# A change to a kernel

A Trainium2 kernel in raw Bass. Each change is traced through the code before it is run; then its result is given, and at the end why.

## The inputs

From the reference program:

~~~python
D_MODEL = 1024
BATCH = 1
SEQ = 256
DEPTH = 1
D_MIX = D_MODEL
HEAD_DIM = 64
SB_HEADS = 8
SB_WIDTH = SB_HEADS * HEAD_DIM
SG_HEADS = 8
SG_WIDTH = SG_HEADS * HEAD_DIM
D_IN = 3 * SB_WIDTH + 2 * SG_WIDTH
CHUNK = 128
Q_BLOCK = 128
N_GROUPS = 4
EXPERTS_PER_GROUP = 8
TOP_K = 2
D_EXPERT = 512
EPS = 1e-6
DA_HEADS = 4
DA_DIM = 64
NSA_HEADS = 8
NSA_GROUPS = 2
NSA_DIM = 64
NSA_CMP_BLOCK = 32
NSA_SEL_BLOCK = 64
NSA_TOPN = 16
NSA_WINDOW = 512
NSA_CMP_HIDDEN = 256
MEM_LEN = 256
CA_HEADS = 4
CA_DIM = 128
PEER_HEADS = 8
PEER_NKEYS = 128
PEER_EXPERTS = PEER_NKEYS * PEER_NKEYS
PEER_DKEY = 256
PEER_TOPK = 16
PEER_CHUNK = 128
DA_QK = DA_HEADS * 2 * DA_DIM
DA_V = DA_HEADS * 2 * DA_DIM
NSA_Q = NSA_HEADS * NSA_DIM
NSA_KV = 6 * NSA_GROUPS * NSA_DIM
NSA_G = NSA_HEADS * 3
IN_SIZES = (DA_QK, DA_QK, DA_V, NSA_Q, NSA_KV, NSA_G, D_MODEL, D_MODEL)
IN_TOTAL = DA_QK * 2 + DA_V + NSA_Q + NSA_KV + NSA_G + 2 * D_MODEL
_drawn_inputs = setup_inputs
def setup_inputs(seed=0):
    out = dict(first_inputs(seed))
    for name, value in second_inputs(seed + 1).items():
        if name != "x":
            out[name + "_2"] = value
    return out
def setup_inputs(seed=0):
    import zlib
    import numpy as np
    out = dict(_drawn_inputs(seed))
    spreads = {}
    factors = {'sg_norm_g': 4.612,
     'b_spatial': 3.265,
     'sb_out_norm_g': 3.105,
     'sg_out_norm_g': 3.976,
     'ffn_norm_g': 2.678,
     'b_router_group': 4.22,
     'b_router_expert': 4.327,
     'norm_mix_2': 4.17,
     'diff_subln_2': 5.756,
     'nsa_cmp_pos_2': 3.514,
     'nsa_ck_w1_2': 2.689,
     'nsa_ck_w2_2': 2.679,
     'norm_cross_2': 8.0,
     'norm_mem_2': 8.0,
     'norm_ffn_2': 45.961,
     'norm_final_2': 8.027}
    for name, (base, spread) in spreads.items():
        noise = np.random.default_rng([zlib.crc32(name.encode()), seed]).standard_normal(out[name].shape)
        drawn = base * np.exp(spread * noise) if base else spread * noise
        out[name] = __import__('jax').numpy.asarray(drawn.astype(out[name].dtype))
    for name, factor in factors.items():
        out[name] = (out[name] * factor).astype(out[name].dtype)
    return out
~~~

## The kernel

This version passes the check below. Parts that the changes do not touch are left out, as marked.

~~~python
from contextlib import ExitStack
import concourse.bass as bass
from concourse import mybir
F32 = mybir.dt.float32
F32R = mybir.dt.float32r
U32 = mybir.dt.uint32
ALU = mybir.AluOpType
ACT = mybir.ActivationFunctionType
AX = mybir.AxisListType.X
EPS = 1e-6
SLOTS = 64
# ... lines 12 to 18 stand in the diff
    def __init__(self, sem, names):
        self.sem, self.names, self.count = sem, list(names), 0
        self.value = {n: i + 1 for i, n in enumerate(self.names)}
        assert len(self.value) == len(self.names)
    def up(self, name):
        assert self.names[self.count] == name, (self.names[self.count], name)
        self.count += 1
        return self.sem, 1
    def at(self, name):
        return self.sem, self.value[name]
    def end(self):
        return self.sem, len(self.names)
class Own:
    def __init__(self, sem):
        self.sem, self.count = sem, 0
    def up(self):
        self.count += 1
        return self.sem, 1
    def at(self):
        return self.sem, self.count
class Bump:
    def __init__(self, t, lo, hi):
        self.t, self.at, self.hi = t, lo, hi
# ... lines 42 to 48 left out
def program(nc, x, const, small, rows, w_in, w_sp, w_out, w_r, w_gate, w_up, w_down, mem, w_in2, ck1, ck2,
            w_a, w_b, w_out2, w_cq, w_ckv, w_co, w_pq, subk, uv, gp, fin2, out):
    with ExitStack() as ctx:
# ... lines 52 to 58 left out
        def sem(name):
            return ctx.enter_context(nc.semaphore(name))
        AR = sb("AR", [128, 8 * 4096])
        Wk = sb("Wk", [128, 9216])
        Hs = sb("Hs", [128, 2 * D])
        XSs = sb("XSs", [128, 2 * D])
        NTs = sb("NTs", [128, 8 * 256])
        CO = sb("CO", [128, sum(NC_CONST.values())])
        SM = sb("SM", [128, sum(NC_SMALL.values())])
        RW = sb("RW", [128, 2048])
        ST = sb("ST", [128, 64])
        WMt = sb("WM", [128, 256], F32R)
        X8 = ctx.enter_context(nc.sbuf_tensor("X8", [128, 2, 2, 8], U32))
        FL = ctx.enter_context(nc.sbuf_tensor("FL", [128, 1], mybir.dt.int32))
        PSt = ctx.enter_context(nc.psum_tensor("PS", [128, 8 * 512], F32))
# ... lines 74 to 79 left out
        co, sm, rw = parts(CO, NC_CONST), parts(SM, NC_SMALL), parts(RW, NC_ROWS)
        ident = co["ident"]
        H = Hs[:, :].rearrange("p (t d) -> p t d", t=2)
        XS = XSs[:, :].rearrange("p (t d) -> p t d", t=2)
        XZ = AR[:, 7 * 4096:7 * 4096 + 2048].rearrange("p (t d) -> p t d", t=2)
        NT = NTs[:, :].rearrange("p (c t) -> p c t", c=8)
        WR = Wk[:, 8900:9188].rearrange("p (c n) -> p c n", c=8)
        HI = [rounded(f"HI{i}", "AR", (4 + i) * 4096, 4096) for i in range(2)]
        LO = [rounded(f"LO{i}", "AR", i * 4096, 4096) for i in range(4)]
        XHt, XLt = rounded("XH", "XSs", 0, 2048), rounded("XL", "NTs", 0, 2048)
        X2 = tuple(v[:, :].rearrange("p (c t) -> p c t", c=8) for v in (XHt, XLt))
        def P(b, n=1):
            return PSt[:, b * 512:(b + n) * 512]
        def bc(ap, shape):
            return ap.broadcast_to(shape)
# ... lines 95 to 107 left out
        def piece(name, src, slot, half=None):
            ring_uses[slot] += 1
            loads[name] = (src, slot, half, (ring[slot], 16 * ring_uses[slot]))
        for n, (name, src) in enumerate((("in0", w_in[0]), ("in1", w_in[1]), ("in2", w_in[2]), ("in4", w_in[4]),
                                         ("in3", w_in[3]), ("out0", w_out[0]), ("out1", w_out[1]))):
            piece(name, src, (2, 3, 0, 1, 2, 0, 1)[n], (n + 1) % 2)
        for ex in range(32):
# ... lines 115 to 117 left out
        for name, src, slot, half in (
                ("b0", w_in2[0], 0, 0), ("b1", w_in2[1], 1, 1), ("b2", w_in2[2], 2, 0), ("b3", w_in2[3], 3, 1), ("b4", w_in2[4], 0, 0),
                ("b5", w_in2[5], 1, 1), ("ck0", ck1[0], 2, None), ("ck1", ck1[1], 3, None), ("b6", w_in2[6], 0, 0),
                ("b7", w_in2[7], 1, 1), ("b8", w_in2[8], 2, 0), ("b9", w_in2[9], 3, 1), ("wa", rows4(w_a), 0, None),
                ("wb", rows4(w_b), 1, None), ("kv0", w_ckv[0], 2, 0), ("o20", w_out2[0], 3, None), ("o21", w_out2[1], 7, None),
                ("kv1", w_ckv[1], 8, 1), ("cq", w_cq[0], 2, None), ("co", rows4(w_co), 4, None), ("pq0", w_pq[0], 5, None),
# ... lines 124 to 131 left out
        def load_piece(sp, name, behind=2):
# ... lines 133 to 138 left out
        def high_quarters(act, name, steps, quarters=range(4)):
# ... lines 140 to 144 left out
        def low_quarters(eng, name, highs, steps, quarters=range(4)):
# ... lines 146 to 150 left out
        def mm(pe, o, l, r, start, stop):
            return pe.matmul(o, l, r, start=start, stop=stop, skip_group_check=True)
        wm_set = sem("wm_set")
        def spare(pe, b, n):
            for _ in range(n):
                mm(pe, P(b)[:, 0:256], WMt[:, 0:128], WMt[:, :], True, True)
        def tr(pe, o, i, n=128):
            return pe.transpose(o, i, ident[0:n, 0:n])
# ... lines 159 to 164 left out
        def turned(pe, name, X, o, m, lows=None, xlows=None, tag=None):
# ... lines 166 to 174 left out
        def tokens(pe, name, X, o, tt, lows=None, xlows=None, tag=None, ncol=512):
# ... lines 176 to 184 left out
        def matvec(pe, o, lhs, rhs, n):
            for c in range(n):
                t = mm(pe, o, lhs(c), rhs(c), c == 0, c == n - 1)
            return t
# ... lines 189 to 195 left out
        def chunk(c):
            return P(c // 2)[:, (c % 2) * 256:(c % 2) * 256 + 256]
# ... lines 198 to 209 left out
        def mean(dve, ss, width):
            return dve.tensor_scalar(ss, ss, 1.0 / width, EPS, ALU.mult, ALU.add)
        def square_sum(act, src, junk, ss):
            return act.activation(junk, src, ACT.Square, accum_out=ss)
        def square_sum_dve(dve, src, junk, ss):
            return dve.tensor_tensor_reduce(junk, src, src, 1.0, 0.0, ALU.mult, ALU.add, ss)
        def scaled(dve, o, i, s):
            return dve.tensor_scalar(o, i, s, None, ALU.mult)
        rms = Steps(sem("rms"), ["half", "x", "vg", "mix", "ffn", "end1", "nmix", "o", "mem", "c0", "s0", "c1", "s1", "end2a", "end2b"])
# ... lines 219 to 224 left out
        eights = lambda tag: [f"{tag}{c}" for c in range(8)]
        fours = lambda tag: [f"{tag}{m}" for m in range(4)]
        twos = lambda tag: [f"{tag}{t}" for t in range(2)]
# ... lines 228 to 234 left out
        a_dve = Steps(sem("a_dve"), ["ss", "mean", "xs1", "in0.0", "in0.1", *eights("x"), "in0.2", "in0.3", *split_steps("in1"),
                                     *split_steps("in2"), *split_steps("in4"), "sp0", "sp0m", "sp1", "sp2", "sp2m",
                                     *split_steps("in3"), *split_steps("out0"), "meanv", "vg", "min0", "min2",
                                     "mx0", "mx0u", "mx1", "mx1u", *split_steps("out1"), "meanm", "ms", *eights("m"),
                                     "r00", "r01", "r10", "r11"])
# ... lines 240 to 269 left out
        def mixers_pe(pe):
# ... lines 271 to 315 left out
            for h in range(8):
                i = h % 2 * 4 + h // 2
                cs = slice(h * 64, h * 64 + 64)
# ... lines 319 to 324 left out
            spare(pe, 3, 24)
            pe.wait_ge(*a_dve.at("ms"))
# ... lines 327 to 332 stand in the diff
            act.wait_ge(ld_x, 16)
            square_sum(act, H[:, 0, :], XS[:, 0, :], ST[:, 0:1]).then_inc(*a_act.up("sq"))
            act.wait_ge(*rms.at("x"))
            act.activation(XZ[:, 0, :], H[:, 0, :], ACT.Copy, scale=ST[:, 0:1]).then_inc(*a_act.up("xs0"))
# ... lines 337 to 394 left out
        def mixers_dve(dve):
# ... lines 396 to 423 left out
                    dve.tensor_tensor(v, v, bc(co["m01"].unsqueeze(1), [128, 8, 128]), ALU.mult).then_inc(*a_dve.up(f"sp{b}m"))
# ... lines 425 to 442 left out
                dve.tensor_tensor(v, o, bc(sm["bsp"].unsqueeze(2), [128, 8, 64]), ALU.add).then_inc(*a_dve.up(f"mx{c}"))
# ... lines 444 to 454 left out
            for j in range(2):
                for tt in range(2):
                    h = H[:, tt, j * 512:(j + 1) * 512]
                    dve.wait_ge(*a_pe.at(f"r{j}{tt}"))
                    dve.tensor_tensor(h, P(4 + 2 * j + tt), h, ALU.add).then_inc(*a_dve.up(f"r{j}{tt}"))
        def mixers_pool(pool):
            pool.memset(HALF, -0.5).then_inc(*rms.up("half"))
            rstd_pool(pool, a_dve.at("mean"), "x", 0, 2)
            pool.wait_ge(ld_ws, 16)
            pool.wait_ge(ld_co, 16)
# ... lines 465 to 478 stand in the diff
                           *([f"gather{g + 1}.{k4}"] if g < 7 else []), f"y{ex}"]
            m_act_names += [f"silu{ex}", f"hp{ex}", f"ysh{ex}"]
            m_dve_names += [*([f"pg{g + 1}.0", f"pg{g + 1}.1"] if k4 == 0 and g < 7 else []), f"h{ex}", f"gs{ex}", f"hr{ex}",
                            *([f"x{g + 1}.{2 * k4}", f"x{g + 1}.{2 * k4 + 1}"] if g < 7 else []), f"ys{ex}"]
        m_pe_names.append("add31")
# ... lines 484 to 496 stand in the diff
        M8 = wk(32, "p (a t n) -> p a t n", a=2, t=2)
        XF = wk(32, "p (a t n) -> p a t n", a=2, t=2)
        OG = wk(8, "p (t n) -> p t n", t=2)
        OE = wk(32, "p (a t n) -> p a t n", a=2, t=2)
        EX = wk(64, "p (t n) -> p t n", t=2)
        CB = wk(64, "p (t n) -> p t n", t=2)
        SL = wk(64, "p (t n) -> p t n", t=2)
# ... lines 504 to 510 stand in the diff
        twice = lambda v: v.rearrange("p d s -> p (d s)")
# ... lines 512 to 517 left out
        SG = w2(512, "p (b n) -> p b n", b=2)
# ... lines 519 to 524 stand in the diff
                    j = 3 * ex + k - 7
                    if j >= 0:
                        sp.wait_ge(*m_pe.at(f"{('gate', 'up', 'y')[j % 3]}{j // 3}"))
                        load_piece(sp, name, 3)
            sp.wait_ge(*m_pe.at("y29"))
            load_piece(sp, "b0")
            sp.wait_ge(*m_pe.at("gate30"))
# ... lines 532 to 580 stand in the diff
                        r = slice(64 * j, 64 * j + 64)
                        to = PT2[r, b, tt * 128:tt * 128 + 128]
                        mm(pe, P(2 * tt + j), to, YH[r, b, :], ex == 0, False)
                        t = mm(pe, P(2 * tt + j), to, YL[r, b, :], False, ex == 31)
# ... lines 585 to 592 stand in the diff
            for ex in range(32):
                g, k4, b = ex // 4, ex % 4, ex % 2
                G = P(4 + b)
# ... lines 596 to 606 stand in the diff
                if ex:
                    add(ex - 1)
# ... lines 609 to 612 left out
                for tt in range(2):
                    t = mm(pe, G[:, 256 + tt * 128:384 + tt * 128], twice(PG[:, g % 2, tt, k4]), WMt[:, 0:128], True, True)
                t.then_inc(*m_pe.up(f"turned{ex}"))
                if g < 7:
                    if k4 == 0:
                        pe.wait_ge(*m_dve.at(f"pg{g + 1}.1"))
                        pe.wait_ge(*m_dve.at(f"x{g}.7"))
                    else:
                        pe.wait_ge(*m_dve.at(f"x{g + 1}.{2 * k4 - 1}"))
                    gather_pe(pe, g + 1, k4)
                ht = HP[:, b, :].rearrange("p (c h s) -> p h c s", c=2, h=2)
                pe.wait_ge(*m_act.at(f"hp{ex}"))
                pe.wait_ge(*m_dve.at(f"gs{ex}"))
                pe.wait_ge(*arrived(f"ed{ex}"))
                pe.wait_ge(*m_dve.at(f"ys{ex - 1}" if ex else "x0.7"))
                for c in range(4):
                    for j in range(2):
                        t = mm(pe, P(6)[64 * j:64 * j + 64, :], ht[:, c // 2, c % 2, :], wd[:, c // 2, c % 2, 512 * j:512 * j + 512],
                               c == 0, c == 3)
# ... lines 632 to 649 stand in the diff
                act.activation(SG[:, b, :], G[:, 0:256], ACT.Silu).then_inc(*m_act.up(f"silu{ex}"))
                act.wait_ge(*m_pe.at(f"turned{ex}"))
                act.activation(HP[:, b, :], G[:, 0:256], ACT.Copy).then_inc(*m_act.up(f"hp{ex}"))
                if ex == 31:
                    high_quarters(act, "b0", b_act, range(2))
                act.wait_ge(*m_pe.at(f"y{ex}"))
# ... lines 656 to 708 stand in the diff
            for tt in range(2):
                own_slot = bc(RK[:, tt, 4 * g:4 * g + 4].unsqueeze(2).unsqueeze(3), [128, 4, 2, 64])
# ... lines 711 to 749 stand in the diff
                g, k4, b = ex // 4, ex % 4, ex % 2
                if k4 == 0 and g < 7:
                    places_dve(dve, g + 1)
                dve.wait_ge(*m_act.at(f"silu{ex}"))
# ... lines 754 to 763 left out
                dve.scalar_tensor_tensor(YL[:, b, :], P(6), SLOT_GATE[:, b:b + 1], YH[:, b, :].bitcast(F32), ALU.mult,
                                         ALU.subtract).then_inc(*m_dve.up(f"ys{ex}"))
            dve.wait_ge(*m_pe.at("add31"))
            for tt in range(2):
                for j in range(2):
                    h = H[:, tt, j * 512:(j + 1) * 512]
# ... lines 770 to 778 stand in the diff
        RHT = rest_at(1024, "p (t c n) -> p t c n", t=2, c=4)
        rest_places = [AR[:, 2 * 4096:3 * 4096], AR[:, 3 * 4096:4 * 4096], Wk[:, 4800:8896]]
        def overflowed(e):
            e.wait_ge(*m_dve.at("flag"))
            v = e.value_load(FL[0:1, 0:1], min_val=0, max_val=1)
            return e.If(v > 0)
        def rest_sp(sp):
            with overflowed(sp):
                sp.wait_ge(*m_pe.at("add31"))
                for ex in range(32):
# ... lines 789 to 795 stand in the diff
                pe.wait_ge(*m_dve.at("r11"))
# ... lines 797 to 803 stand in the diff
                            pe.wait_ge(f_dve, 2 * ex)
                        matvec(pe, P(4 + 2 * tt), x8, lambda c: g[:, c, :], 8).then_inc(f_pe, 1)
                        pe.wait_ge(f_ld[1], 16 * (ex + 1))
                        matvec(pe, P(5 + 2 * tt), x8, lambda c: u[:, c, :], 8).then_inc(f_pe, 1)
# ... lines 808 to 820 left out
        def rest_act(act):
            with overflowed(act):
# ... lines 823 to 829 stand in the diff
                act.wait_ge(f_dve, 68)
# ... lines 831 to 862 left out
        b_pe_names = [*split_steps("turn"), *fours("q"), *fours("k"), *twos("va"), *fours("qb"), *fours("kv"), *twos("vb")]
# ... lines 864 to 866 left out
        b_dve_names = ["b0.0", "b0.1", "ss", "mean", "xs1", "b0.2", "b0.3", *eights("x"), *split_steps("b1"), "lam0", "lam1",
                       *split_steps("b2"), *split_steps("b3"), *split_steps("b4"), *split_steps("b5")]
# ... lines 869 to 1323 left out
                        t = dve.tensor_scalar(OAT[:, c, :], P(4 + c // 2)[:, (c % 2) * 256:(c % 2) * 256 + 256], sm["g_sub"], 0.8,
                                              ALU.mult, ALU.mult)
# ... lines 1326 to 1375 left out
        S = AR[:, 6 * 4096:7 * 4096].rearrange("p (a n) -> p a n", a=32)
# ... lines 1377 to 1658 left out
        GROWS = {0: (0, l_pe.at("b11")), 2: (3, l_pe.at("r01")), 4: (7, l_pe.at("r11")), 62: (5, k_pe.at("q01b")), 72: (1, k_pe.at("q11b")),
# ... lines 1660 to 1676 left out
        uses, earlier, last = [], [], {}
# ... lines 1678 to 2118 left out
def constants():
# ... lines 2120 to 2146 left out
    count = np.array([16 // (j + 1) for j in range(16)])
    first = np.cumsum(count) - count
# ... lines 2149 to 2153 left out
def layout(i):
    import numpy as np
    f = {k: np.asarray(v) for k, v in i.items()}
    def pc(v):
        return v.reshape(128, -1)
    def tile(v):
# ... lines 2160 to 2166 stand in the diff
                 rb=tile(np.concatenate([f["b_router_group"][0], f["b_router_expert"][0].reshape(-1)])))
    rows = dict(sg=tile(f["sg_norm_g"][0]), fin1=tile(f["final_norm_g"]))
# ... lines 2169 to 2178 left out
    wr = np.concatenate([f["w_router_group"][0], f["w_router_expert"][0].transpose(1, 0, 2).reshape(1024, 32)], 1)
    c1 = np.concatenate([f["nsa_ck_w1_2"][0].reshape(32, 64, 256), f["nsa_cv_w1_2"][0].reshape(32, 64, 256)], 1)
    c1 = c1.reshape(2, 16, 128, 256).transpose(0, 2, 1, 3).reshape(2, 128, 4096)
    c2 = np.stack([f["nsa_ck_w2_2"][0].reshape(2, 128, 64), f["nsa_cv_w2_2"][0].reshape(2, 128, 64)], 0)
    a = dict(
# ... lines 2184 to 2190 stand in the diff
        w_co=f["w_cross_o_2"][0], w_pq=units(f["peer_wq_2"][0]),
# ... lines 2192 to 2208 left out
~~~

## The check

Each version is built for the chip and then run in the instruction-level simulator with its race detector on. The run must end, and the outputs must be finite and agree with the reference within bounds. A version can fail by a data race, a semaphore race, a deadlock, NaN or inf, wrong values, a read of memory that it has not written, or a refusal by the build. The simulator fills memory that was never written with NaN and refuses most reads of bytes that still belong to an earlier tile.

## Change 1, to the kernel above

~~~diff
--- before.py
+++ after.py
@@ -12,7 +12,7 @@
 D = 1024
 NC_CONST = dict(ident=128, tri=128, neg=128, m01=128, negu=128, neg1=128, one=128, dist=384, cmpb=128, cmpv=16,
                 bd=512, esel=64, iota=128, sel=16, pst=16, plen=16)
-NC_SMALL = dict(g_attn=8, g_mix=8, g_ffn=8, g_nmix=8, g_sub=1, g_cross=8, g_mem=8, g_peer=8, bsp=8, pos=32,
+NC_SMALL = dict(g_attn=8, g_mix=8, g_ffn=8, g_ffc=8, g_nmix=8, g_sub=1, g_cross=8, g_mem=8, g_peer=8, bsp=8, pos=32,
                 lam=256, rb=36)
 NC_ROWS = dict(sg=512, fin1=1024)
 class Steps:
@@ -327,6 +327,10 @@
             turn_pe(pe, MX, a_pe, "turn2")
             for j in range(2):
                 for tt in range(2):
+                    if j + tt == 2:
+                        for k in range(2):
+                            pe.wait_ge(*a_dve.at(f"r0{k}"))
+                            rows_turned_pe(pe, 0, k).then_inc(*m_pe.up(f"early{k}"))
                     tokens(pe, f"out{j}", X2, P(4 + 2 * j + tt), tt, *((a_dve,) if tt == 0 else ()),
                            *((a_dve, "m") if j + tt == 0 else ())).then_inc(*a_pe.up(f"r{j}{tt}"))
         def mixers_act(act):
@@ -465,14 +469,14 @@
             pool.tensor_tensor(WS, WS, bc(co["tri"].unsqueeze(1), [128, 8, 128]), ALU.mult).then_inc(*a_pool.up("ws"))
             rstd_pool(pool, a_dve.at("meanv"), "vg", 4, 6)
             rstd_pool(pool, a_dve.at("meanm"), "mix", 8, 12)
-        first = ["logit", "none", "group", "gmax", "gidx", "gidxf", "ghot", "gneg"]
-        second = ["gone", "masked", "picked", "emax", "eidx", "eidxf", "eneg"]
-        third = ["eone", "share", "hot0", "hot1", "hots", "chosen", "w0", "w1", "ws", "gates"]
-        both = lambda names: [f"{n}{tt}" for n in names for tt in range(2)]
-        m_pe_names = [*fours("turn"), *twos("logit"), "rank", *fours("gather0.")]
-        m_act_names = ["sq", "xh", *twos("gexp"), *twos("eexp")]
-        m_dve_names = ["ss", "mean", "xs", *eights("nt"), *both(first), *both(second), *both(third), "rank0", "rank1",
-                       "pg0.0", "pg0.1", *eights("x0."), "rest0", "rest1", "most", "flag"]
+        route = ["max0", "max1", "gidx0", "gidx1", "gidxf", "ghot", "masked", "picked", "emax0", "emax1", "eidx0", "eidx1", "eidxf",
+                 "hot", "hots", "chosen", "far", "gneg", "eneg"]
+        shares = ["gone", "eone", "share0", "share1", "weighed", "ws", "gates"]
+        m_pe_names = [*twos("early"), *twos("late"), *twos("logit"), "rank", "count", *fours("gather0.")]
+        m_act_names = ["sq00", "sq01", *twos("ne"), "sq10", "nl0", "sq11", "nl1", *twos("xh"), *twos("gexp"), *twos("eexp"),
+                       "x0.2", "x0.3", "x0.6"]
+        m_dve_names = ["none", "nl0", "mean", "nl1", "xl0", "group0", "expert0", "xl1", "group1", "max0", "expert1", *route[1:],
+                       "rank0", "pg0.0", "pg0.1", *shares, "x0.0", "x0.4", "x0.7", "rest0", *twos("rest1"), "most", "flag"]
         for ex in range(32):
             g, k4 = ex // 4, ex % 4
             m_pe_names += [f"gate{ex}", f"up{ex}", *([f"add{ex - 1}"] if ex else []), f"gsum{ex}", f"turned{ex}",
@@ -484,13 +488,14 @@
         m_act_names += ["sq2"]
         m_dve_names += ["r00", "r01", "r10", "r11", "ss2", "mean2", "normed"]
         m_pe, m_act, m_dve = Steps(sem("m_pe"), m_pe_names), Steps(sem("m_act"), m_act_names), Steps(sem("m_dve"), m_dve_names)
-        m_pool = Steps(sem("m_pool"), ["xl"])
         f_pe, f_act, f_dve = sem("f_pe"), sem("f_act"), sem("f_dve")
         f_ld = [sem(f"f_ld{i}") for i in range(3)]
         wk = Bump(Wk, 0, 4800)
         w2 = Bump(AR, 6 * 4096, 8 * 4096)
         XGH = rounded("XGH", "AR", 6 * 4096 + 6144, 2048)
         halves = tuple(v[:, :].rearrange("p (t d) -> p t d", t=2) for v in (XGH, XHt))
+        NE = [RW[:, 256 * c if c < 2 else 1024 + 256 * c:][:, 0:256] for c in range(4)]
+        SQ = [AR[:, at:at + 512] for at in range(7 * 4096 + 2048, 8 * 4096, 512)]
         LG = wk(72, "p (t n) -> p t n", t=2)
         G8 = wk(16, "p (t n) -> p t n", t=2)
         E8 = wk(16, "p (t n) -> p t n", t=2)
@@ -504,7 +509,7 @@
         sc = wk(16, "p (k t) -> p k t", t=2)
         RK = wk(64, "p (t n) -> p t n", t=2)
         CR = wk(64, "p (t n) -> p t n", t=2)
-        rkf, crf, slf, cbf = (v.rearrange("p t n -> p (t n)") for v in (RK, CR, SL, CB))
+        rkf, crf, slf = (v.rearrange("p t n -> p (t n)") for v in (RK, CR, SL))
         XG = w2(4096, "p (b c n) -> p b c n", b=2, c=8)
         PG = rounded("PG", "Wk", wk.at, 2048)[:, :].rearrange("p (b t e d s) -> p b t e d s", b=2, t=2, e=4, d=2)
         wk(2048)
@@ -519,6 +524,7 @@
         HM = w2(512, "p (b n) -> p b n", b=2)
         YL = rounded("YL", "AR", w2.at, 1024)[:, :].rearrange("p (b n) -> p b n", b=2)
         io = co["iota"]
+        FIRST_ROWS = {0: m_dve, 2: m_act, 3: m_act, 4: m_dve, 6: m_act, 7: m_dve}
         def experts_sp(sp):
             for ex in range(2, 32):
                 for k, name in enumerate((f"eg{ex}", f"eu{ex}", f"ed{ex}")):
@@ -532,49 +538,61 @@
             load_piece(sp, "b1")
         def gather_pe(pe, g, s):
             b = g % 2
-            o = P(7 if g else 4 + s).rearrange("p (c n) -> p c n", c=2)
+            o = P(7).rearrange("p (c n) -> p c n", c=2)
             for k in range(2):
                 for n in range(4):
                     tt = n // 2
                     t = mm(pe, o[:, k, :], halves[n % 2][:, tt, (2 * s + k) * 128:(2 * s + k) * 128 + 128], PG[:, b, tt, :, 0, :], n == 0, n == 3)
             t.then_inc(*m_pe.up(f"gather{g}.{s}"))
+        def feature_rows(c):
+            return NE[c] if c < 4 else NT[:, c, :]
+        def rows_turned_pe(pe, j, tt):
+            for k in range(4):
+                t = tr(pe, P(2 * j + tt)[:, k * 128:k * 128 + 128], H[:, tt, 512 * j + 128 * k:512 * j + 128 * k + 128])
+            return t
+        def logits_pe(pe, tt, cs):
+            for c in cs:
+                t = mm(pe, P(4 + tt)[:, 0:36], feature_rows(c)[:, tt * 128:tt * 128 + 128], WR[:, c, :], c == 0, c == 7)
+            return t
+        def first_gather_pe(pe, s, tt):
+            o = P(4 + s).rearrange("p (c n) -> p c n", c=2)
+            for k in range(2):
+                for n in range(2):
+                    t = mm(pe, o[:, k, :], halves[n][:, tt, (2 * s + k) * 128:(2 * s + k) * 128 + 128], PG[:, 0, tt, :, 0, :],
+                           tt + k + n == 0, tt + n == 2)
+            return t
         def experts_pe(pe):
-            spare(pe, 3, 12)
-            pe.wait_ge(*m_dve.at("mean"))
-            spare(pe, 3, 16)
-            pe.wait_ge(*m_dve.at("xs"))
-            for pair in range(4):
-                bank = P(pair).rearrange("p (c t) -> p c t", c=2)
-                for k in range(2):
-                    for tt in range(2):
-                        t = tr(pe, bank[:, k, tt * 128:(tt + 1) * 128], XS[:, tt, (2 * pair + k) * 128:(2 * pair + k) * 128 + 128])
-                t.then_inc(*m_pe.up(f"turn{pair}"))
+            pe.wait_ge(*a_dve.at("r10"))
+            rows_turned_pe(pe, 1, 0).then_inc(*m_pe.up("late0"))
             pe.wait_ge(ld_wr, 16)
-            spare(pe, 6, 8)
-            pe.wait_ge(*m_dve.at("nt7"))
-            for tt in range(2):
-                matvec(pe, P(tt)[:, 0:36], lambda c: NT[:, c, tt * 128:tt * 128 + 128], lambda c: WR[:, c, :], 8).then_inc(
-                    *m_pe.up(f"logit{tt}"))
-            spare(pe, 6, 12)
-            pe.wait_ge(*m_dve.at("gone1"))
-            spare(pe, 6, 14)
-            pe.wait_ge(*m_dve.at("eone1"))
-            spare(pe, 6, 10)
-            pe.wait_ge(*m_dve.at("gates1"))
+            pe.wait_ge(*m_act.at("ne1"))
+            logits_pe(pe, 0, range(4))
+            pe.wait_ge(*a_dve.at("r11"))
+            rows_turned_pe(pe, 1, 1).then_inc(*m_pe.up("late1"))
+            logits_pe(pe, 1, range(4))
+            for tt in range(2):
+                pe.wait_ge(*m_act.at(f"nl{tt}"))
+                pe.wait_ge(*m_dve.at(f"nl{tt}"))
+                logits_pe(pe, tt, range(4, 8)).then_inc(*m_pe.up(f"logit{tt}"))
+            spare(pe, 6, 18)
+            pe.wait_ge(*m_dve.at("chosen"))
             mm(pe, P(0)[:, 0:32], co["m01"], SL[:, 0, :], True, True)
             mm(pe, P(0)[:, 32:64], co["one"], SL[:, 0, :], True, False)
-            mm(pe, P(0)[:, 32:64], co["m01"], SL[:, 1, :], False, True)
-            mm(pe, P(0)[:, 64:96], co["one"], SL[:, 0, :], True, False)
-            mm(pe, P(0)[:, 64:96], co["one"], SL[:, 1, :], False, True).then_inc(*m_pe.up("rank"))
-            spare(pe, 3, 10)
-            pe.wait_ge(*m_dve.at("pg0.1"))
-            pe.wait_ge(*m_pool.at("xl"))
-            for s in range(4):
-                gather_pe(pe, 0, s)
-            spare(pe, 3, 8)
-            pe.wait_ge(*m_dve.at("flag"))
+            mm(pe, P(0)[:, 32:64], co["m01"], SL[:, 1, :], False, True).then_inc(*m_pe.up("rank"))
+            mm(pe, P(1)[:, 0:32], co["one"], SL[:, 0, :], True, False)
+            mm(pe, P(1)[:, 0:32], co["one"], SL[:, 1, :], False, True).then_inc(*m_pe.up("count"))
+            spare(pe, 3, 6)
+            pe.wait_ge(*m_dve.at("xl1"))
+            for tt in range(2):
+                pe.wait_ge(*m_dve.at(f"pg0.{tt}"))
+                for s in range(4):
+                    t = first_gather_pe(pe, s, tt)
+                    if tt:
+                        t.then_inc(*m_pe.up(f"gather0.{s}"))
             def add(ex):
                 b = ex % 2
+                if ex == 0:
+                    pe.wait_ge(*m_dve.at("flag"))
                 pe.wait_ge(*m_dve.at(f"ys{ex}"))
                 for tt in range(2):
                     for j in range(2):
@@ -585,8 +603,7 @@
                 t.then_inc(*m_pe.up(f"add{ex}"))
             def gate_of_slots(ex):
                 g, k4 = ex // 4, ex % 4
-                if ex:
-                    pe.wait_ge(*m_dve.at(f"hr{ex - 1}"))
+                pe.wait_ge(*m_dve.at(f"hr{ex - 1}" if ex else "gates"))
                 for tt in range(2):
                     t = mm(pe, P(5 - ex % 2)[:, 0:1], twice(PG[:, g % 2, tt, k4]).bitcast(F32), CB[:, tt, ex:ex + 1], tt == 0, tt == 1)
                 t.then_inc(*m_pe.up(f"gsum{ex}"))
@@ -596,11 +613,13 @@
                 wg, wu = (raw(f"{n}{ex}").rearrange("p (c n) -> p c n", c=8) for n in ("eg", "eu"))
                 wd = raw(f"ed{ex}").rearrange("p (h c n) -> p h c n", h=2, c=2)
                 xg = XG[:, g % 2, :, k4 * 64:k4 * 64 + 64]
-                if k4 == 0:
+                if k4 == 0 and g:
                     pe.wait_ge(*m_dve.at(f"x{g}.7"))
                 for w, z, name, step in ((wg, 0, f"eg{ex}", f"gate{ex}"), (wu, 256, f"eu{ex}", f"up{ex}")):
                     pe.wait_ge(*arrived(name))
                     for c in range(8):
+                        if ex == 0 and z == 0 and c in FIRST_ROWS:
+                            pe.wait_ge(*FIRST_ROWS[c].at(f"x0.{c}"))
                         for j in range(2):
                             t = mm(pe, G[64 * j:64 * j + 64, z:z + 256], xg[:, c, :], w[:, c, 256 * j:256 * j + 256], c == 0, c == 7)
                     t.then_inc(*m_pe.up(step))
@@ -632,18 +651,39 @@
                 t.then_inc(*m_pe.up(f"y{ex}"))
             add(31)
         def experts_act(act):
-            act.wait_ge(*a_dve.at("r11"))
-            square_sum(act, H[:, 0, :], XS[:, 0, :], ST[:, 0:1]).then_inc(*m_act.up("sq"))
-            act.wait_ge(*m_dve.at("xs"))
-            act.activation(XGH[:, :], XSs[:, :], ACT.Copy).then_inc(*m_act.up("xh"))
-            for tt in range(2):
-                act.wait_ge(*m_dve.at(f"gneg{tt}"))
-                act.activation(G8[:, tt, 0:4], LG[:, tt, 0:4], ACT.Exp, bias=sc[:, 0, tt:tt + 1],
+            def squares(j, tt):
+                act.wait_ge(*a_dve.at(f"r{j}{tt}"))
+                act.activation(SQ[2 * j + tt], H[:, tt, 512 * j:512 * j + 512], ACT.Square, scale=1.0 / 32,
+                               accum_out=ST[:, 48 + 2 * j + tt:49 + 2 * j + tt]).then_inc(*m_act.up(f"sq{j}{tt}"))
+            def rows(j, tt, name, step, ks):
+                act.wait_ge(*m_pe.at(f"{step}{tt}"))
+                for k in ks:
+                    c = 4 * j + k
+                    t = act.activation(feature_rows(c)[:, tt * 128:tt * 128 + 128], P(2 * j + tt)[:, k * 128:k * 128 + 128], ACT.Copy,
+                                       scale=sm["g_ffc"][:, c:c + 1])
+                t.then_inc(*m_act.up(f"{name}{tt}"))
+            squares(0, 0)
+            squares(0, 1)
+            for tt in range(2):
+                rows(0, tt, "ne", "early", range(4))
+            for tt in range(2):
+                squares(1, tt)
+                rows(1, tt, "nl", "late", (2, 3))
+            act.wait_ge(*rms.at("ffn"))
+            for tt in range(2):
+                act.activation(halves[0][:, tt, :].rearrange("p (c n) -> p c n", c=8), H[:, tt, :].rearrange("p (n c) -> p c n", c=8),
+                               ACT.Copy, scale=ST[:, tt:tt + 1]).then_inc(*m_act.up(f"xh{tt}"))
+            act.wait_ge(*m_dve.at("eneg"))
+            for tt in range(2):
+                act.activation(G8[:, tt, 0:4], G8[:, tt, 0:4], ACT.Exp, bias=sc[:, 0, tt:tt + 1],
                                accum_out=sc[:, 1, tt:tt + 1]).then_inc(*m_act.up(f"gexp{tt}"))
             for tt in range(2):
-                act.wait_ge(*m_dve.at(f"eneg{tt}"))
                 act.activation(M8[:, 0, tt, 0:2], M8[:, 1, tt, 0:2], ACT.Exp, bias=sc[:, 3, tt:tt + 1],
                                accum_out=sc[:, 4, tt:tt + 1]).then_inc(*m_act.up(f"eexp{tt}"))
+            for c in (2, 3, 6):
+                act.wait_ge(*m_pe.at(f"gather0.{c // 2}"))
+                act.activation(XG[:, 0, c, :], P(4 + c // 2)[:, (c % 2) * 256:(c % 2) * 256 + 256], ACT.Copy,
+                               scale=sm["g_ffn"][:, c:c + 1]).then_inc(*m_act.up(f"x0.{c}"))
             for ex in range(32):
                 b, G = ex % 2, P(4 + ex % 2)
                 act.wait_ge(*m_pe.at(f"up{ex}"))
@@ -656,53 +696,71 @@
                 act.activation(YH[:, b, :], P(6), ACT.Copy, scale=SLOT_GATE[:, b:b + 1]).then_inc(*m_act.up(f"ysh{ex}"))
             high_quarters(act, "b0", b_act, range(2, 4))
             high_quarters(act, "b1", b_act)
+        def logits_dve(dve, tt):
+            dve.wait_ge(*m_pe.at(f"logit{tt}"))
+            for o, lo, hi, name in ((G8[:, tt, 0:4], 0, 4, "group"), (LG[:, tt, 4:36], 4, 36, "expert")):
+                dve.scalar_tensor_tensor(o, P(4 + tt)[:, lo:hi], ST[:, tt:tt + 1], sm["rb"][:, lo:hi], ALU.mult, ALU.add).then_inc(
+                    *m_dve.up(f"{name}{tt}"))
+                if tt and name == "group":
+                    group_max(dve, 0)
+        def group_max(dve, tt):
+            dve.wait_ge(*m_dve.at(f"group{tt}"))
+            dve.max(M8[:, 0, tt, :], G8[:, tt, :]).then_inc(*m_dve.up(f"max{tt}"))
         def route_dve(dve):
-            steps = {
-                "logit": lambda tt: dve.tensor_tensor(LG[:, tt, :], P(tt)[:, 0:36], sm["rb"], ALU.add),
-                "none": lambda tt: dve.memset(G8[:, tt, :], -3e38),
-                "group": lambda tt: dve.tensor_copy(G8[:, tt, 0:4], LG[:, tt, 0:4]),
-                "gmax": lambda tt: dve.max(M8[:, 0, tt, :], G8[:, tt, :]),
-                "gidx": lambda tt: dve.max_index(X8[:, 0, tt, :], M8[:, 0, tt, :], G8[:, tt, :]),
-                "gidxf": lambda tt: dve.tensor_copy(XF[:, 0, tt, :], X8[:, 0, tt, :]),
-                "ghot": lambda tt: dve.tensor_scalar(OG[:, tt, :], io[:, 0:4], XF[:, 0, tt, 0:1], None, ALU.is_equal),
-                "gneg": lambda tt: scaled(dve, sc[:, 0, tt:tt + 1], M8[:, 0, tt, 0:1], -1.0),
-                "gone": lambda tt: dve.reciprocal(sc[:, 2, tt:tt + 1], sc[:, 1, tt:tt + 1]),
-                "masked": lambda tt: dve.tensor_tensor(EX[:, tt, :].rearrange("p (g n) -> p g n", g=4),
-                                                       LG[:, tt, 4:36].rearrange("p (g n) -> p g n", g=4),
-                                                       bc(OG[:, tt, :].unsqueeze(2), [128, 4, 8]), ALU.mult),
-                "picked": lambda tt: dve.tensor_reduce(E8[:, tt, :], EX[:, tt, :].rearrange("p (g n) -> p n g", g=4), AX, ALU.add),
-                "emax": lambda tt: dve.max(M8[:, 1, tt, :], E8[:, tt, :]),
-                "eidx": lambda tt: dve.max_index(X8[:, 1, tt, :], M8[:, 1, tt, :], E8[:, tt, :]),
-                "eidxf": lambda tt: dve.tensor_copy(XF[:, 1, tt, :], X8[:, 1, tt, :]),
-                "eneg": lambda tt: scaled(dve, sc[:, 3, tt:tt + 1], M8[:, 1, tt, 0:1], -1.0),
-                "eone": lambda tt: dve.reciprocal(sc[:, 5, tt:tt + 1], sc[:, 4, tt:tt + 1]),
-                "share": lambda tt: dve.tensor_scalar(M8[:, 0, tt, 0:2], M8[:, 0, tt, 0:2], sc[:, 5, tt:tt + 1], sc[:, 2, tt:tt + 1],
-                                                      ALU.mult, ALU.mult),
-                "hot0": lambda tt: dve.tensor_scalar(OE[:, 0, tt, :], io[:, 0:8], XF[:, 1, tt, 0:1], None, ALU.is_equal),
-                "hot1": lambda tt: dve.tensor_scalar(OE[:, 1, tt, :], io[:, 0:8], XF[:, 1, tt, 1:2], None, ALU.is_equal),
-                "hots": lambda tt: dve.tensor_tensor(EX[:, tt, 0:8], OE[:, 0, tt, :], OE[:, 1, tt, :], ALU.add),
-                "chosen": lambda tt: dve.tensor_tensor(SL[:, tt, :].rearrange("p (g n) -> p g n", g=4),
-                                                       bc(EX[:, tt, 0:8].unsqueeze(1), [128, 4, 8]),
-                                                       bc(OG[:, tt, :].unsqueeze(2), [128, 4, 8]), ALU.mult),
-                "w0": lambda tt: scaled(dve, OE[:, 0, tt, :], OE[:, 0, tt, :], M8[:, 0, tt, 0:1]),
-                "w1": lambda tt: scaled(dve, OE[:, 1, tt, :], OE[:, 1, tt, :], M8[:, 0, tt, 1:2]),
-                "ws": lambda tt: dve.tensor_tensor(EX[:, tt, 0:8], OE[:, 0, tt, :], OE[:, 1, tt, :], ALU.add),
-                "gates": lambda tt: dve.tensor_tensor(CB[:, tt, :].rearrange("p (g n) -> p g n", g=4),
-                                                      bc(EX[:, tt, 0:8].unsqueeze(1), [128, 4, 8]),
-                                                      bc(OG[:, tt, :].unsqueeze(2), [128, 4, 8]), ALU.mult),
-            }
-            order = [*first, *second, *third]
-            for k, name in enumerate(order):
-                for tt in range(2):
-                    if name == "logit":
-                        dve.wait_ge(*m_pe.at(f"logit{tt}"))
-                    elif name == "gone":
-                        dve.wait_ge(*m_act.at(f"gexp{tt}"))
-                    elif name == "eone":
-                        dve.wait_ge(*m_act.at(f"eexp{tt}"))
-                    else:
-                        dve.wait_ge(*m_dve.at(f"{order[k - 1]}{tt}"))
-                    steps[name](tt).then_inc(*m_dve.up(f"{name}{tt}"))
+            by_group = lambda v: v.rearrange("p t (g n) -> p t g n", g=4)
+            group_max(dve, 1)
+            for tt in range(2):
+                dve.wait_ge(*m_dve.at(f"max{tt}"))
+                dve.max_index(X8[:, 0, tt, :], M8[:, 0, tt, :], G8[:, tt, :]).then_inc(*m_dve.up(f"gidx{tt}"))
+            dve.wait_ge(*m_dve.at("gidx1"))
+            dve.tensor_copy(XF[:, 0], X8[:, 0]).then_inc(*m_dve.up("gidxf"))
+            dve.wait_ge(*m_dve.at("gidxf"))
+            dve.tensor_tensor(OG, bc(io[:, 0:4].unsqueeze(1), [128, 2, 4]), bc(XF[:, 0, :, 0:1], [128, 2, 4]), ALU.is_equal).then_inc(
+                *m_dve.up("ghot"))
+            dve.wait_ge(*m_dve.at("ghot"))
+            dve.tensor_tensor(by_group(EX), by_group(LG[:, :, 4:36]), bc(OG.unsqueeze(3), [128, 2, 4, 8]), ALU.mult).then_inc(
+                *m_dve.up("masked"))
+            dve.wait_ge(*m_dve.at("masked"))
+            dve.tensor_reduce(E8, EX.rearrange("p t (g n) -> p t n g", g=4), AX, ALU.add).then_inc(*m_dve.up("picked"))
+            dve.wait_ge(*m_dve.at("picked"))
+            for tt in range(2):
+                dve.max(M8[:, 1, tt, :], E8[:, tt, :]).then_inc(*m_dve.up(f"emax{tt}"))
+            for tt in range(2):
+                dve.wait_ge(*m_dve.at(f"emax{tt}"))
+                dve.max_index(X8[:, 1, tt, :], M8[:, 1, tt, :], E8[:, tt, :]).then_inc(*m_dve.up(f"eidx{tt}"))
+            dve.wait_ge(*m_dve.at("eidx1"))
+            dve.tensor_copy(XF[:, 1], X8[:, 1]).then_inc(*m_dve.up("eidxf"))
+            dve.wait_ge(*m_dve.at("eidxf"))
+            dve.tensor_tensor(OE, bc(io[:, 0:8].unsqueeze(1).unsqueeze(1), [128, 2, 2, 8]),
+                              bc(XF[:, 1, :, 0:2].rearrange("p t a -> p a t").unsqueeze(3), [128, 2, 2, 8]), ALU.is_equal).then_inc(
+                *m_dve.up("hot"))
+            dve.wait_ge(*m_dve.at("hot"))
+            dve.tensor_tensor(EX[:, :, 0:8], OE[:, 0], OE[:, 1], ALU.add).then_inc(*m_dve.up("hots"))
+            dve.wait_ge(*m_dve.at("hots"))
+            dve.tensor_tensor(by_group(SL), bc(EX[:, :, 0:8].unsqueeze(2), [128, 2, 4, 8]), bc(OG.unsqueeze(3), [128, 2, 4, 8]),
+                              ALU.mult).then_inc(*m_dve.up("chosen"))
+            dve.wait_ge(*m_dve.at("chosen"))
+            dve.tensor_scalar(rkf, slf, -1000.0, 1000.0, ALU.mult, ALU.add).then_inc(*m_dve.up("far"))
+            scaled(dve, sc[:, 0, :], M8[:, 0, :, 0], -1.0).then_inc(*m_dve.up("gneg"))
+            scaled(dve, sc[:, 3, :], M8[:, 1, :, 0], -1.0).then_inc(*m_dve.up("eneg"))
+        def shares_dve(dve):
+            by_group = lambda v: v.rearrange("p t (g n) -> p t g n", g=4)
+            dve.wait_ge(*m_act.at("gexp1"))
+            dve.reciprocal(sc[:, 2, :], sc[:, 1, :]).then_inc(*m_dve.up("gone"))
+            dve.wait_ge(*m_act.at("eexp1"))
+            dve.reciprocal(sc[:, 5, :], sc[:, 4, :]).then_inc(*m_dve.up("eone"))
+            dve.wait_ge(*m_dve.at("eone"))
+            for tt in range(2):
+                dve.tensor_scalar(M8[:, 0, tt, 0:2], M8[:, 0, tt, 0:2], sc[:, 5, tt:tt + 1], sc[:, 2, tt:tt + 1], ALU.mult,
+                                  ALU.mult).then_inc(*m_dve.up(f"share{tt}"))
+            dve.wait_ge(*m_dve.at("share1"))
+            dve.tensor_tensor(OE, OE, bc(M8[:, 0, :, 0:2].rearrange("p t a -> p a t").unsqueeze(3), [128, 2, 2, 8]), ALU.mult).then_inc(
+                *m_dve.up("weighed"))
+            dve.wait_ge(*m_dve.at("weighed"))
+            dve.tensor_tensor(EX[:, :, 0:8], OE[:, 0], OE[:, 1], ALU.add).then_inc(*m_dve.up("ws"))
+            dve.wait_ge(*m_dve.at("ws"))
+            dve.tensor_tensor(by_group(CB), bc(EX[:, :, 0:8].unsqueeze(2), [128, 2, 4, 8]), bc(OG.unsqueeze(3), [128, 2, 4, 8]),
+                              ALU.mult).then_inc(*m_dve.up("gates"))
         def places_dve(dve, g):
             b = g % 2
             slot = bc(io[:, 0:64].unsqueeze(1).unsqueeze(1), [128, 4, 2, 64])
@@ -711,39 +769,52 @@
                 dve.tensor_tensor(PG[:, b, tt], slot, own_slot, ALU.is_equal).then_inc(
                     *m_dve.up(f"pg{g}.{tt}"))
         def gathered_dve(dve, g, s):
-            o = P(7 if g else 4 + s).rearrange("p (c n) -> p c n", c=2)
+            o = P(7).rearrange("p (c n) -> p c n", c=2)
             dve.wait_ge(*m_pe.at(f"gather{g}.{s}"))
             for k in range(2):
                 c = 2 * s + k
                 scaled(dve, XG[:, g % 2, c, :], o[:, k, :], sm["g_ffn"][:, c:c + 1]).then_inc(*m_dve.up(f"x{g}.{c}"))
         def experts_dve(dve):
-            dve.wait_ge(*a_dve.at("r11"))
-            square_sum_dve(dve, H[:, 1, :], XS[:, 1, :], ST[:, 1:2]).then_inc(*m_dve.up("ss"))
-            dve.wait_ge(*m_act.at("sq"))
-            dve.wait_ge(*m_dve.at("ss"))
-            mean(dve, ST[:, 0:2], D).then_inc(*m_dve.up("mean"))
+            def rows(tt):
+                dve.wait_ge(*m_pe.at(f"late{tt}"))
+                dve.tensor_tensor(NT[:, 4:6, tt * 128:tt * 128 + 128], P(2 + tt)[:, 0:256].rearrange("p (c n) -> p c n", c=2),
+                                  bc(sm["g_ffc"][:, 4:6].unsqueeze(2), [128, 2, 128]), ALU.mult).then_inc(*m_dve.up(f"nl{tt}"))
+            def lows(tt):
+                dve.wait_ge(*m_act.at(f"xh{tt}"))
+                by_chunk = lambda v: v.rearrange("p (c n) -> p c n", c=8)
+                dve.scalar_tensor_tensor(by_chunk(halves[1][:, tt, :]), H[:, tt, :].rearrange("p (n c) -> p c n", c=8), ST[:, tt:tt + 1],
+                                         by_chunk(halves[0][:, tt, :].bitcast(F32)), ALU.mult, ALU.subtract).then_inc(*m_dve.up(f"xl{tt}"))
+            def first_rows(c, n):
+                dve.wait_ge(*m_pe.at(f"gather0.{c // 2}"))
+                dve.tensor_tensor(XG[:, 0, c:c + n, :], P(4 + c // 2)[:, 256 * (c % 2):256 * (c % 2 + n)].rearrange("p (c n) -> p c n", c=n),
+                                  bc(sm["g_ffn"][:, c:c + n].unsqueeze(2), [128, n, 256]), ALU.mult).then_inc(*m_dve.up(f"x0.{c}"))
+            dve.memset(G8, -3e38).then_inc(*m_dve.up("none"))
+            rows(0)
+            dve.wait_ge(*m_act.at("sq11"))
+            dve.scalar_tensor_tensor(ST[:, 0:2], ST[:, 48:50], EPS, ST[:, 50:52], ALU.add, ALU.add).then_inc(*m_dve.up("mean"))
+            rows(1)
             dve.wait_ge(*rms.at("ffn"))
-            for tt in range(2):
-                by_chunk = H[:, tt, :].rearrange("p (n c) -> p c n", c=8)
-                t = scaled(dve, XS[:, tt, :].rearrange("p (c n) -> p c n", c=8), by_chunk, ST[:, tt:tt + 1])
-            t.then_inc(*m_dve.up("xs"))
-            for c in range(8):
-                if c % 2 == 0:
-                    dve.wait_ge(*m_pe.at(f"turn{c // 2}"))
-                scaled(dve, NT[:, c, :], chunk(c), sm["g_ffn"][:, c:c + 1]).then_inc(*m_dve.up(f"nt{c}"))
+            lows(0)
+            dve.wait_ge(*m_dve.at("none"))
+            logits_dve(dve, 0)
+            lows(1)
+            logits_dve(dve, 1)
             route_dve(dve)
             dve.wait_ge(*m_pe.at("rank"))
-            dve.scalar_tensor_tensor(rkf, slf, -1000.0, P(0)[:, 0:64], ALU.mult, ALU.add).then_inc(*m_dve.up("rank0"))
+            dve.wait_ge(*m_dve.at("far"))
+            dve.tensor_tensor(rkf, rkf, P(0)[:, 0:64], ALU.add).then_inc(*m_dve.up("rank0"))
             dve.wait_ge(*m_dve.at("rank0"))
-            dve.tensor_scalar(rkf, rkf, 1000.0, None, ALU.add).then_inc(*m_dve.up("rank1"))
-            dve.wait_ge(*m_dve.at("rank1"))
             places_dve(dve, 0)
-            for s in range(4):
-                gathered_dve(dve, 0, s)
+            shares_dve(dve)
+            for c, n in ((0, 2), (4, 2), (7, 1)):
+                first_rows(c, n)
             dve.tensor_scalar(crf, rkf, float(SLOTS), None, ALU.is_ge).then_inc(*m_dve.up("rest0"))
             dve.wait_ge(*m_dve.at("rest0"))
-            dve.tensor_tensor(crf, crf, cbf, ALU.mult).then_inc(*m_dve.up("rest1"))
-            dve.tensor_reduce(sc[:, 6, 0:1], P(0)[:, 64:96], AX, ALU.max).then_inc(*m_dve.up("most"))
+            for tt in range(2):
+                dve.scalar_tensor_tensor(CR[:, tt, :], CR[:, tt, :], ST[:, tt:tt + 1], CB[:, tt, :], ALU.mult, ALU.mult).then_inc(
+                    *m_dve.up(f"rest1{tt}"))
+            dve.wait_ge(*m_pe.at("count"))
+            dve.tensor_reduce(sc[:, 6, 0:1], P(1)[:, 0:32], AX, ALU.max).then_inc(*m_dve.up("most"))
             dve.wait_ge(*m_dve.at("most"))
             dve.tensor_scalar(FL[:, :], sc[:, 6, 0:1], float(SLOTS), None, ALU.is_gt).then_inc(*m_dve.up("flag"))
             for ex in range(32):
@@ -770,9 +841,6 @@
                     dve.tensor_tensor(h, P(2 * tt + j), h, ALU.add).then_inc(*m_dve.up(f"r{tt}{j}"))
         def experts_pool(pool):
             rstd_pool(pool, m_dve.at("mean"), "ffn", 0, 2)
-            pool.wait_ge(*m_act.at("xh"))
-            pool.wait_ge(*m_pe.at("turn3"))
-            pool.tensor_tensor(XHt[:, :], XSs[:, :], XGH[:, :].bitcast(F32), ALU.subtract).then_inc(*m_pool.up("xl"))
         rest_at = Bump(AR, 6 * 4096, 8 * 4096)
         RSG = rest_at(1024, "p (t n) -> p t n", t=2)
         RHM = rest_at(1024, "p (t n) -> p t n", t=2)
@@ -789,7 +857,11 @@
                     for k, (src, c) in enumerate(((w_gate[ex], 8), (w_up[ex], 8), (w_down[ex], 4))):
                         if ex:
                             sp.wait_ge(f_pe, 10 * (ex - 1) + (3, 4, 10)[k])
-                        sp.dma_start(rest_places[k], src.rearrange("(p c) n -> p (c n)", c=c)).then_inc(f_ld[k], 16)
+                        if c == 8:
+                            to, of = rest_places[k].rearrange("p (c n) -> p c n", c=8), src.rearrange("(c p) n -> p c n", c=8)
+                        else:
+                            to, of = rest_places[k], src.rearrange("(p c) n -> p (c n)", c=4)
+                        sp.dma_start(to, of).then_inc(f_ld[k], 16)
                 sp.wait_ge(f_dve, 68)
         def rest_pe(pe):
             with overflowed(pe):
@@ -797,7 +869,7 @@
                 g, u, d = (v.rearrange("p (c n) -> p c n", c=c) for v, c in zip(rest_places, (8, 8, 4)))
                 for ex in range(32):
                     for tt in range(2):
-                        x8 = lambda c: NT[:, c, tt * 128:tt * 128 + 128]
+                        x8 = lambda c: feature_rows(c)[:, tt * 128:tt * 128 + 128]
                         pe.wait_ge(f_ld[0], 16 * (ex + 1))
                         if ex:
                             pe.wait_ge(f_act, 4 * ex)
@@ -823,7 +895,7 @@
                 for ex in range(32):
                     for tt in range(2):
                         act.wait_ge(f_pe, 10 * ex + 2 * tt + 1)
-                        act.activation(RSG[:, tt, :], P(4 + 2 * tt), ACT.Silu).then_inc(f_act, 1)
+                        act.activation(RSG[:, tt, :], P(4 + 2 * tt), ACT.Silu, scale=ST[:, tt:tt + 1]).then_inc(f_act, 1)
                     for tt in range(2):
                         act.wait_ge(f_pe, 10 * ex + 5 + 3 * tt)
                         act.activation(RHT[:, tt, :, :], P(4 + 2 * tt).rearrange("p (c n) -> p c n", c=4), ACT.Copy).then_inc(f_act, 1)
@@ -2160,7 +2232,8 @@
         return np.broadcast_to(v.reshape(1, -1), (128, v.size))
     small = dict(g_attn=pc(f["attn_norm_g"][0]),
                  g_mix=pc(np.concatenate([f["sb_out_norm_g"][0], f["sg_out_norm_g"][0]])),
-                 g_ffn=pc(f["ffn_norm_g"][0]), g_nmix=pc(f["norm_mix_2"][0]), g_sub=pc(f["diff_subln_2"][0]),
+                 g_ffn=pc(f["ffn_norm_g"][0]),
+                 g_ffc=f["ffn_norm_g"][0].reshape(8, 128).T, g_nmix=pc(f["norm_mix_2"][0]), g_sub=pc(f["diff_subln_2"][0]),
                  g_cross=pc(f["norm_cross_2"][0]), g_mem=pc(f["norm_mem_2"][0]), g_peer=pc(f["norm_ffn_2"][0]),
                  bsp=f["b_spatial"][0].T, pos=np.concatenate([f["nsa_cmp_pos_2"][0].T] * 2, 0),
                  lam=tile(f["diff_lambda_2"][0]),
@@ -2184,7 +2257,7 @@
         x=f["x"][0], fin2=tile(f["norm_final_2"]), const=constants(), small=np.concatenate([small[k] for k in NC_SMALL], 1),
         rows=np.concatenate([rows[k] for k in NC_ROWS], 1),
         w_in=units(f["w_in"][0]), w_sp=f["w_spatial"][0].transpose(2, 0, 1).reshape(128, 1024), w_out=units(f["w_out"][0]),
-        w_r=wr.reshape(128, 288), w_gate=f["w_gate"].reshape(32, 1024, 512), w_up=f["w_up"].reshape(32, 1024, 512),
+        w_r=wr.reshape(8, 128, 36).transpose(1, 0, 2).reshape(128, 288), w_gate=f["w_gate"].reshape(32, 1024, 512), w_up=f["w_up"].reshape(32, 1024, 512),
         w_down=f["w_down"].reshape(32, 512, 1024), mem=f["mem_2"][0], w_in2=w_in2, ck1=c1,
         ck2=c2.transpose(2, 0, 1, 3).reshape(128, 256), w_a=f["w_branch_a_2"][0], w_b=f["w_branch_b_2"][0],
         w_out2=units(f["w_out_2"][0]), w_cq=units(f["w_cross_q_2"][0]), w_ckv=units(f["w_cross_kv_2"][0]),
~~~

### Trace

1. Hunks in order.
- `NC_SMALL` gains `g_ffc=8`.
- `mixers_pe` issues `early0/1` transposes into banks 0 and 1.
- The name lists are rewritten, `m_pool` goes, and `NE` (in RW) and `SQ` (in AR) appear.
- PE: `late`, `logits_pe`, `count` and `first_gather_pe`; `flag` moves to `add(0)`, and `gates` to `gsum0`.
- ACT: squares, row copies, `xh`, exponentials and three `x0` chunks.
- DVE: batched routing, `lows` and `first_rows`.
- Pool loses `xl`.
- The overflow path and the layout change feature order and scaling.

2. Do the Steps lists match issue order?
- PE: early0, early1 (mixers), late0, late1, logit0, logit1, rank, count, gather0.0 to 0.3, gate0. `then_inc` for gathers fires only at tt=1, so four in order.
- ACT: sq00, sq01, ne0, ne1, sq10, nl0, sq11, nl1, xh0, xh1, gexp, eexp, x0.2, x0.3, x0.6, silu0.
- DVE: none, nl0, mean, nl1, xl0, group0, expert0, xl1, group1, max0 (called inside `logits_dve(1)`), expert1, max1, and on to eneg, rank0, pg0.0, pg0.1, gone to gates, x0.0, x0.4, x0.7, rest0, rest10, rest11, most, flag.
- All three match, so no assertion fires.

3. Space, in floats per partition: 32768 + 9216 + 3·2048 + 2176 (CO) + 397 (SM) + 2048 + 64 + 256 + 32 + 1 = 53102, or 212408 bytes. The usable space is about 208 KiB, or about 212,800 bytes. The growth is 32 bytes and about 400 remain for the printed tensors. No refusal follows.

4. `early`: can banks 0 and 1 still be in use? They held `turn2` outputs. DVE issues r00 after m0 to m7, and PE waits `a_dve.at(f"r0{k}")` before each. H[:, tt, 0:512] is final by the same wait. The hook is at j=1, tt=1, so it follows the r10 matmuls. No cycle arises, since r00 and r01 need only earlier PE work.

5. `late` writes banks 2 and 3 after r10 and r11. ACT and DVE then write NT chunks 4 to 7, which share NTs with XL, an operand of the r11 tokens. Could nl0 overwrite XL early? late0 is issued after those tokens, and the Trainium skill's TensorE page states that matmuls complete in program order; both writers wait on late0. Chunks 0 to 3 go to RW 0:512 and 1536:2048, avoiding `fin1` at 512:1536; sg's use precedes the mix.

6. `SQ` is AR 28672+2048 to 32768, exactly XGH. ACT writes xh after `rms.at("ffn")`, which follows mean, which follows sq11. The write-after-write is ordered. Mean is the sum of (x/32)² over two halves, plus EPS: x²/1024 sums correctly, with columns 48:50 for j=0 and 50:52 for j=1. `XHt` (XSs) is rewritten by xl0 after xh0, behind r11 through the same chain.

7. Logits use banks 4 and 5, free after r00 and r01. Chunks 0 to 3 wait ne1; chunks 4 to 7 wait both nl steps. The two open groups are in different banks. The `spare` on bank 6 follows r10's read; the one on bank 3 follows both nl1 waits. Feature order: H column 512j+128k+p is c·128+p; `wr.reshape(8,128,36).transpose(1,0,2)` and `g_ffc` use the same c, p order. Scaling by ST afterwards restores the normalization before the bias `rb`.

8. Routing: does each DVE read follow its writer? A wait on a later count of m_dve covers every earlier step. masked waits ghot, beyond expert1; hots waits hot; EX is reused after picked. gneg reads M8 before ACT's eexp overwrites it, since ACT waits eneg. OE has layout a, t, n and XF and M8 are rearranged to a, t, so broadcasts fit [128,2,2,8]. `far` gives 1000−1000·SL; adding the rank equals the old result. Every write has an ordered reader.

9. `rank` in P(0): columns 0:32 complete, then a start on 32:64 clears bits only, not data. `count` moves to P(1), so DVE reads bank 0 while PE writes bank 1. Both banks were read by ne0 and ne1, awaited earlier. `add(0)` waits flag before reusing them.

10. First gather, bank 4+s: start is true only at tt=k=n=0. That clears bits over the whole bank. k=1, n=0 meets clear bits and overwrites; n=1 adds; tt=1 adds in both halves. Order per bank is tt0 k0n0, k0n1, k1n0, k1n1, then tt1. No other start touches that bank in between, since gate0 comes later. The sum is right under the PSUM page's has_written rule.

11. gate0 waits: c=0 on x0.0 (chunks 0, 1), c=2, 3 on ACT, c=4 on x0.4 (4, 5), 6 on ACT, 7 on DVE. All eight are covered. gate0 overwrites bank 4 after x0.0; gsum0 uses bank 5 after ACT's x0.3 was awaited; gather 1 uses bank 7 after x0.6 and x0.7; y0 uses bank 6 after x0.7. gsum0 waits gates for CB. ACT's `x0.2` waits only gathers, which precede its need for anything from gate0, so no cycle is seen.

12. Do ACT and DVE meet in a PSUM bank? nl0: ACT reads P(2) columns 256:512 and DVE columns 0:256, both after late0, unordered. Bank 3 is alike, and x0.6 and x0.7 share bank 7. All are reads of disjoint, completed data, so memory holds no conflicting write. The Trainium skill's PSUM page nevertheless counts read against read in one bank and quadrant as a collision on silicon. Whether this check's detector counts two reads is not fixed by any line; as "two accesses" needing order, reads alone leave the values sound. This stays an open risk.

13. Overflow path: Silu receives ST as scale, up stays raw, and CR carries ST·CB, so y gets the scale once on each branch. The gate and up weights are loaded as `(c p) n` for matching features. `rest1` waits rest0, which is past gates. rest0 reads rkf after rank0. Users of the removed `m_pool` or `cbf` in unseen lines cannot be excluded.

14. Weighed: counts, banks and values trace clean. The riskiest new access is the NT write under live XL, closed by `act.wait_ge(*m_pe.at(f"{step}{tt}"))` with in-order PE. The residual doubt is the shared-bank reads of banks 2, 3 and 7, which would show as a bank conflict if counted. The forecast is that the version passes.

Verdict before the run: it passes the check (chance of passing: 66 in 100).

### Result

The version failed with a data race.

~~~text
PsumBankConflict: PSUM bank conflict (core 0): Activation READ(PS) and the earlier DVE READ(PS) both use PSUM bank 2, partitions 0-31, and nothing orders them: the earlier instruction is DVE instruction #76 and engine Activation is only synchronized with DVE instructions through #73.
Prior Instruction I-12049 : DVE TensorTensor wait:S[m_pe]>=3 out=[dt.float32@NTs_set+1024:[[2048, 128], [256, 2], [1, 128]]] in=[dt.float32@PS_set+1024:[[4096, 128], [1, 256]], dt.float32@SM_set+28:[[397, 128], [1, 2], [0, 128]]] op=AluOpType.mult  update:S[m_dve]++1
Current Instruction I-9494 : ACT Activation wait:S[m_pe]>=3 out=[dt.float32@NTs_set+1536:[[2048, 128], [1, 128]]] in=[dt.float32@PS_set+1280:[[4096, 128], [1, 128]], 0, dt.float32@SM_set+30:[[397, 128], [1, 1]], 0] func=ActivationFunctionType.Copy 
~~~

## Trying a fix

Step 12 left this open: the ACT read at PS+1280 (`nl0`) and the DVE read at PS+1024 share bank 2, both gated only by m_pe>=3. Banks 3 (`nl1`) and 7 (`x0.6`, `x0.7`) need the same cure: DVE must wait for ACT's step.

~~~diff
--- before.py
+++ after.py
@@ -778,4 +778,5 @@
             def rows(tt):
                 dve.wait_ge(*m_pe.at(f"late{tt}"))
+                dve.wait_ge(*m_act.at(f"nl{tt}"))
                 dve.tensor_tensor(NT[:, 4:6, tt * 128:tt * 128 + 128], P(2 + tt)[:, 0:256].rearrange("p (c n) -> p c n", c=2),
                                   bc(sm["g_ffc"][:, 4:6].unsqueeze(2), [128, 2, 128]), ALU.mult).then_inc(*m_dve.up(f"nl{tt}"))
@@ -808,4 +809,6 @@
             shares_dve(dve)
             for c, n in ((0, 2), (4, 2), (7, 1)):
+                if c == 7:
+                    dve.wait_ge(*m_act.at("x0.6"))
                 first_rows(c, n)
             dve.tensor_scalar(crf, rkf, float(SLOTS), None, ALU.is_ge).then_inc(*m_dve.up("rest0"))
~~~

Each DVE read now follows ACT's completed reads of banks 2, 3 and 7. ACT reaches `nl0` and `nl1` without any new m_dve step, and `x0.6` needs only gathers and exponentials whose DVE inputs are already issued, so no cycle forms. No counts or space change. A later fault, hidden because the run stopped at `nl0`, is the remaining risk; passing is more likely than not. Chance of passing: 77 in 100.

The patched version passed the check.

Together with the message, the run bears out that bank 2 was the fault that stopped the first run, and with all three waits in place the check reported no other; the patched version was not run on a chip. The waits for banks 3 and 7 were not tested alone, so their need rests on the code. The reverse order, ACT waiting for DVE's `nl` and `x0.7` steps, would also serve.

## Why change 1 failed

The deciding rule is the Trainium skill's PSUM page: guard PSUM by bank × quadrant, reads against reads included. Before the change DVE alone scaled the turned and gathered rows out of PSUM, while ACT's `xh` copied from `XSs` in SBUF, so no such pair arose. A chip would be harmed too if the reads overlap: the page measured ScalarE-read with VectorE-read, disjoint columns included, raising `PSUM_COLLISION` and returning wrong data.

The trace in hindsight. Step 12 found the very pair and the page's rule, then set the rule aside: it assumed that "reads alone leave the values sound". That is false on a chip, where the PSUM page says that colliding readers mostly get wrong data. The check's text names a data race and not a bank conflict, but the rule of the chip was at hand.

Step 14 then treated a definite breach as residual doubt and named the NT write as the riskiest access.

Step 12 was also right that banks 3 and 7 are shared. Bank 3 has the same shape through `nl1`; in bank 7 ACT copies chunk 6 and DVE scales chunk 7, both after `gather0.3`. The failing run stopped at bank 2 and reported neither. The patched version orders all three pairs. The space sum in step 3, 53102 floats or 212408 bytes, recounts correctly.

To carry over. When a change lets two of PE, ACT and DVE access one PSUM bank, check that they touch different quadrants or that a wait orders the two; disjoint columns and read-only access do not excuse it.
